# A change to a kernel

A Trainium2 kernel in raw Bass. Each change is traced through the code before it is run; then its result is given, and at the end why.

## The inputs

From the reference program:

~~~python
D_MODEL = 1024
BATCH = 1
SEQ = 1024
DEPTH = 1
GRID_W = 64
CTX_LEN = 256
N_MOD = 6
D_MIX = D_MODEL
D_REC = D_MIX // 2
REC_HEADS = 8
REC_HEAD_DIM = D_REC // REC_HEADS
CONV_W = 4
LRU_C = 8.0
D_POOL = D_MIX // 4
POOL_WINDOWS = (2, 4, 8, 16)
POOL_GROUP = D_POOL // len(POOL_WINDOWS)
D_FOUR = D_MIX - D_REC - D_POOL
FOUR_HEADS = 4
FOUR_HEAD_DIM = D_FOUR // FOUR_HEADS
D_IN = 2 * D_REC + D_POOL + D_FOUR
N_GROUPS = 4
EXPERTS_PER_GROUP = 4
N_EXPERTS = N_GROUPS * EXPERTS_PER_GROUP
TOP_K_EXPERT = 2
D_EXPERT = 512
EPS = 1e-6
kernel_name = 'hybrid_rglru_pool_fourier_hmoe_dit'
~~~

The reference program's inputs, by name, type and shape:

~~~text
x: float32 [1, 1024, 1024]
c: float32 [1, 1024]
ctx: float32 [1, 256, 1024]
c_ctx: float32 [1024]
mod_w: float32 [1, 1024, 6144]
mod_b: float32 [1, 6144]
norm_mix_g: float32 [1, 1024]
norm_ffn_g: float32 [1, 1024]
w_in: float32 [1, 1024, 1536]
conv_w: float32 [1, 4, 512]
conv_b: float32 [1, 512]
rec_gate_a_w: float32 [1, 2, 8, 64, 64]
rec_gate_a_b: float32 [1, 2, 512]
rec_gate_x_w: float32 [1, 2, 8, 64, 64]
rec_gate_x_b: float32 [1, 2, 512]
rec_lambda: float32 [1, 2, 512]
pool_w: float32 [1, 4, 64, 64]
pool_scale: float32 [1, 256]
fourier_w: float32 [1, 4, 64, 64]
w_out: float32 [1, 1024, 1024]
router_group_w: float32 [1, 1024, 4]
router_group_b: float32 [1, 4]
router_expert_w: float32 [1, 1024, 16]
router_expert_b: float32 [1, 16]
expert_w_gate: float32 [1, 16, 1024, 512]
expert_w_up: float32 [1, 16, 1024, 512]
expert_w_down: float32 [1, 16, 512, 1024]
final_norm_g: float32 [1024]
~~~

## The kernel

This version passes the check below. Parts that the changes do not touch are left out, as marked.

~~~python
from contextlib import ExitStack
import numpy as np
import concourse.bass as bass
from concourse import mybir
F32 = mybir.dt.float32
F32R = mybir.dt.float32r
BF16 = mybir.dt.bfloat16
I32 = mybir.dt.int32
ALU = mybir.AluOpType
ACT = mybir.ActivationFunctionType
AX = mybir.AxisListType
P = 128
D = 1024
KD = D // P
SEQ = 1024
NT = SEQ // P
CTX = 256
NC_ = CTX // P
ROWS, COLS = 16, 64
D_REC, D_POOL, D_FOUR = 512, 256, 256
D_IN = 2 * D_REC + D_POOL + D_FOUR
NI = D_REC // P
TOT = CTX + SEQ
HALF = 512
GRID_PAD = 8
NE, NG, EPG = 16, 4, 4
DE = 512
KE = DE // P
EPS = 1e-6
GELU_C = float(np.sqrt(2.0 / np.pi))
MAXT = SEQ * 2 // P + NE
TAB = MAXT + 2
NFLD = 5
CO = {}
# ... lines 35 to 40 left out
NCONST = _at
PV = {}
# ... lines 43 to 47 left out
NPV = _at
def constants():
    c = np.zeros((P, NCONST), np.float32)
    def put(name, value):
        c[:, CO[name][0]:CO[name][1]] = value
# ... lines 53 to 62 left out
        for half in range(2):
# ... lines 64 to 81 left out
def build(nc, x, c, ctx, c_ctx, mod_w, mod_b, norm_mix_g, norm_ffn_g, w_in, conv_w, conv_b, gate_a_w, gate_a_b,
          gate_x_w, gate_x_b, lam, pool_w, pool_scale, fourier_w, w_out, rg_w, rg_b, re_w, re_b, wg, wu, wd,
          final_g, consts, dft, out):
    xn_d = nc.dram_tensor("normed_rows", [SEQ, D], F32).ap()
    x1_d = nc.dram_tensor("mixed_rows", [SEQ, D], F32).ap()
    y_d = nc.dram_tensor("expert_rows", [MAXT, P, D], F32).ap()
    es = ExitStack()
    with es:
# ... lines 90 to 92 left out
        def at(name, shape, dt, off):
            size = int(np.prod(shape[1:])) * (2 if dt == BF16 else 4)
            assert base + off + size <= end, (name, base + off + size - end)
            free_at[0] = max(free_at[0], off + size)
            return nc.alloc_sbuf_tensor_at(name, list(shape), dt, offset=base + off)
        cursor = [0]
        def keep(name, shape, dt=F32):
            off = cursor[0]
            size = int(np.prod(shape[1:])) * (2 if dt == BF16 else 4)
            cursor[0] += (size + 31) // 32 * 32
            return at(name, shape, dt, off)
        def sem(name):
            return es.enter_context(nc.semaphore(name))
        bank = [es.enter_context(nc.psum_tensor(f"bank{i}", [P, HALF], F32)) for i in range(8)]
# ... lines 107 to 116 left out
        LG = keep("LG", [P, NT, NG + NE])
# ... lines 118 to 121 left out
        PHASE = cursor[0]
        def K(name):
            return cst[:, CO[name][0]:CO[name][1]]
        ident, ones = K("ident"), K("ones")
        def V(name, i=None):
            a, b = PV[name]
            return pv[:, a:b] if i is None else pv[:, a + i:a + i + 1]
        o = PHASE
        hT = at("hT", [P, KD, SEQ], F32, o)
        wout_sb = at("wout_sb", [P, KD, D], F32, o); o += 32768
        yT = at("yT", [P, KD, SEQ], F32, o)
        xt = at("xt", [P, NT, D], F32, o); o += 32768
        hTc = at("hTc", [P, KD, CTX], F32, o)
        scr = at("scr", [P, D], F32, o)
        shr = at("shr", [P, D], F32, o + 4096); o += 8192
        wring = at("wring", [P, 3, KD, P], F32, o); o += 12288
        dring = at("dring", [P, 3, SEQ], F32, o - 12288)
        mring = at("mring", [P, 2, KD, 256], F32, o)
        gff = at("gff", [P, D], F32, o); o += 16384
        macc = at("macc", [P, D], F32, o); o += 4096
        rec0 = o
        RH = [at(f"RH{d}", [P, TOT], F32, o + 5120 * d) for d in range(2)]
        IH = [at(f"IH{d}", [P, TOT], F32, o + 10240 + 5120 * d) for d in range(2)]
        AA = [at(f"AA{d}", [P, TOT], F32, o + 20480 + 5120 * d) for d in range(2)]
        Q = at("Q", [P, TOT], F32, o + 30720); o += 35840
        mrow = at("mrow", [2, 2 * D], F32, rec0)
        U = [at(f"U{d}", [P, TOT], F32, o + 5120 * d) for d in range(2)]; o += 10240
        ZPL = TOT + 6
# ... lines 150 to 169 left out
        NX = 3
# ... lines 171 to 175 left out
        WP = at("WP", [P, KE, 2, 3 * D], F32R, o); o += KE * 2 * 3 * D * 4
        raw = at("raw", [P, KE, 3 * D], F32, o); o += KE * 3 * D * 4
# ... lines 178 to 183 left out
        RK = at("RK", [P, NE, NT], F32, o); o += 512
        rkt = at("rkt", [P, NT], F32, o); o += 32
        RV = at("RV", [P, NE, NT, NFLD], BF16, o); o += 1280
# ... lines 187 to 191 left out
        R_ = {}
# ... lines 193 to 209 left out
        fx = at("fx", [P, NT, D], F32, PHASE + 98304)
# ... lines 211 to 214 left out
        s_mcol = sem("mod_rows_copied")
# ... lines 216 to 218 left out
        s_gb2 = sem("mix_gate_bias_in")
        s_gb5 = sem("ffn_gate_bias_in")
        s_gf = sem("final_gain_in")
        s_bd0 = sem("blockdiag_zeroed")
        s_mod = [sem(f"modw_in{n}") for n in range(4)]
        s_modu = sem("modw_used_by_pe")
        s_modv = sem("modw_used_by_dve")
        s_win = [sem(f"win_in{n}") for n in range(3)]
        s_dft = [sem(f"dft_in{n}") for n in range(3)]
        s_dftu = sem("dft_used")
        s_wout = sem("wout_in")
        s_zero = sem("zero_row")
        s_zero_d = sem("sums_zeroed")
        s_pvp = sem("params_transposed")
        s_pv = sem("params_ready")
        s_sil = sem("silu_tanh")
        s_silu = sem("silu_ready")
# ... lines 236 to 241 left out
        s_z = sem("z_ready")
# ... lines 243 to 249 left out
        s_y = sem("recurrent_done")
# ... lines 251 to 255 left out
        s_py = sem("pool_ready")
        s_csw = sem("csw_product")
        s_cswc = sem("csw_ready")
        s_fc = sem("dft_copied")
        s_fy = sem("fourier_ready")
# ... lines 261 to 289 left out
        s_logu = [sem(f"gate_up_split{j}") for j in range(KE)]
# ... lines 291 to 314 left out
        s_tpa = sem("h_ready_scalar")
        s_tpv = sem("h_ready_vector")
        s_hgu = sem("gate_up_hi")
        s_hdn = sem("down_hi")
        s_pch = sem("prepare_chain")
        s_fg = [sem(f"expert_rows_in{n}") for n in range(NT)]
        s_gb3 = sem("shift_bias_in")
        s_gb4 = sem("scale_bias_in")
        s_gff = sem("ffn_gain_in")
        s_fl = [sem(f"x1_back{n}") for n in range(2)]
        s_fx1 = sem("final_sum")
        s_fs = sem("final_square")
        s_fm = sem("final_mean")
        s_fr = sem("final_root")
        s_fo = sem("final_row")
        s_out = sem("out_stored")
        COLT = [("x", 0), ("g", 0), ("p", 0), ("x", 1), ("g", 1), ("p", 1), ("x", 2), ("g", 2), ("x", 3), ("g", 3),
                ("f", 0), ("f", 1)]
        OFF = {"x": 0, "g": D_REC, "p": 2 * D_REC, "f": 2 * D_REC + D_POOL}
        GATES_AFTER = {("p", 0): 0, ("p", 1): 1, ("g", 2): 2, ("g", 3): 3}
        UNITS = [(ct, part) for ct in COLT for part in ((("c",) if ct[0] == "x" else ()) + (0, 1))]
        UNIT = {u: n for n, u in enumerate(UNITS)}
        GPARTS = [(CTX, HALF), (CTX + HALF, HALF), (0, CTX)]
        GUNITS = [(i, d, g, q) for i in range(NI) for d in range(2) for g in range(2) for q in range(3)]
        NMC = 6 * D // 256
        MORD = (0, 1, 2, 5, 3, 4)
        mod_slot = lambda n: n % 4 if n < 2 * MCH else n % 2
        mod_fill = lambda n: n // 4 + 1 if n < 2 * MCH else 2 * MCH // 4 + (n - 2 * MCH) // 2 + 1
        XPARTS = (range(0, 2), range(2, 6), range(6, 10))
        MCH = D // 256
        block = es.enter_context(nc.Block())
        @block.sync
        def _(sp):
# ... lines 348 to 355 left out
            for name, src in prows:
                sp.dma_start(prow[PV[name][0]:PV[name][1], :], src).then_inc(s_prow, 16)
            xv = x[0].rearrange("(t p) d -> p t d", p=P)
            mv = mod_w[0].rearrange("(k p) n -> p k n", p=P)
            def load_mod(n):
                if 4 <= n < 2 * MCH + 2:
                    sp.wait_ge(s_modu, n - 3)
                if n >= 2 * MCH + 2:
                    sp.wait_ge(s_modv, n - 1 - 2 * MCH)
                a = MORD[n // MCH] * D + n % MCH * 256
                slot = mod_slot(n)
                sp.dma_start(mslot[slot], mv[:, :, a:a + 256]).then_inc(s_mod[slot], 16)
# ... lines 368 to 370 left out
            def load_win(n):
                if n >= 3:
                    sp.wait_ge(s_z, UNIT[(COLT[n - 3], 1)] + 1)
                a = OFF[COLT[n][0]] + COLT[n][1] * P
                sp.dma_start(wring[:, n % 3], wv[:, :, a:a + P]).then_inc(s_win[n % 3], 16)
# ... lines 376 to 392 left out
            sp.dma_start(g2[:], mod_b[0:1, 2 * D:3 * D].partition_broadcast(P).rearrange("p a n -> p (a n)"))\
                .then_inc(s_gb2, 16)
            sp.wait_ge(s_zero, 1)
            for r in range(NE, MAXT):
# ... lines 397 to 399 left out
            for n in range(3, len(COLT)):
# ... lines 401 to 403 left out
                        load_mod(mod_next)
                        mod_next += 1
                if n == 5:
                    sp.wait_ge(s_zero_d, 16 * (MAXT - NE))
                    sp.dma_start(g5[:], everywhere(mod_b[0:1, 5 * D:6 * D])).then_inc(s_gb5, 16)
            sp.dma_start(shr[:], everywhere(mod_b[0:1, 3 * D:4 * D])).then_inc(s_gb3, 16)
            sp.dma_start(scr[:], everywhere(mod_b[0:1, 4 * D:5 * D])).then_inc(s_gb4, 16)
            load_mod(NMC - 2)
            load_mod(NMC - 1)
            sp.wait_ge(s_z, len(UNITS))
            for k in range(NT):
                if k >= 3:
                    sp.wait_ge(s_dftu, k - 2)
                sp.dma_start(dring[:, k % 3], dft[k * P:(k + 1) * P, :]).then_inc(s_dft[k % 3], 16)
                if k == 2:
                    sp.wait_ge(s_modv, 4 * MCH)
                    sp.dma_start(gff[:], everywhere(norm_ffn_g[0:1])).then_inc(s_gff, 16)
            for half in range(2):
                sp.dma_start(wout_sb[:, 4 * half:4 * half + 4],
                             w_out[0].rearrange("(k p) n -> p k n", p=P)[:, 4 * half:4 * half + 4]).then_inc(s_wout, 16)
            sp.wait_ge(s_y, NI)
            for t in range(NX):
                sp.dma_start(xr[t][:], xv[:, t]).then_inc(s_xr[t], 16)
            x1v = x1_d.rearrange("(t p) d -> p t d", p=P)
            xnv = xn_d.rearrange("(t p) d -> p t d", p=P)
            for t in range(NT):
                sp.wait_ge(s_x1, t + 1)
                sp.dma_start(x1v[:, t], xr[t % NX][:]).then_inc(s_x1d[t % NX], 16)
                sp.wait_ge(s_xn, t + 1)
                sp.dma_start(xnv[:, t], xs[t % 2][:]).then_inc(s_xnd[t % 2], 16)
# ... lines 434 to 436 left out
            def load_gate_up(e, j):
                for g, w in enumerate((wg, wu)):
                    a = w[0, e] if isinstance(e, int) else w[0, e].rearrange("a k n -> (a k) n")
                    sp.dma_start(raw[:, j, g * D:(g + 1) * D].rearrange("p (k n) -> p k n", n=HALF),
                                 a[2 * P * j:2 * P * (j + 1), :].rearrange("(k p) n -> p k n", p=P)).then_inc(s_rgu[j], 16)
            def load_down(e, j):
                a = wd[0, e] if isinstance(e, int) else wd[0, e].rearrange("a h n -> (a h) n")
                sp.dma_start(raw[:, j, 2 * D:], a[j * P:(j + 1) * P, :]).then_inc(s_rdn[j], 16)
            sp.wait_ge(s_lg, NT)
            for n in range(NX):
# ... lines 447 to 454 left out
            with sp.Fori(1, NE) as e:
                for j in range(KE):
                    sp.wait_ge(s_logu[j], e)
                    load_gate_up(bass.ds(e, 1), j)
                for j in range(KE):
                    sp.wait_ge(s_lod[j], e)
                    load_down(bass.ds(e, 1), j)
            for j in range(KE):
                sp.wait_ge(s_logu[j], NE)
                sp.wait_ge(s_lod[j], NE)
            for h in range(2):
                sp.dma_start(fx[:, 4 * h:4 * h + 4], x1v[:, 4 * h:4 * h + 4]).then_inc(s_fl[h], 16)
            sp.dma_start(gfin[:], final_g.partition_broadcast(P)).then_inc(s_gf, 16)
            ov = out[0].rearrange("(t p) d -> p t d", p=P)
            for t in range(NT):
                sp.wait_ge(s_fo, t + 1)
                sp.dma_start(ov[:, t], fb[t][:]).then_inc(s_out, 16)
            sp.wait_ge(s_out, 16 * NT)
        @block.gpsimd
        def _(pool):
# ... lines 475 to 484 left out
            def link(ins):
                chain[0] += 1
                ins.then_inc(s_pc, 1)
                pool.wait_ge(s_pc, chain[0])
            def add(o_, a_, b_):
                return pool.tensor_tensor(o_, a_, b_, ALU.add)
            for m in range(2):
# ... lines 492 to 520 left out
                link(pool.tensor_tensor(C0[:, :, 0:COLS], C0[:, :, 0:COLS], icc.to_broadcast([P, ROWS, COLS]),
                                        ALU.mult))
                pool.tensor_tensor(z, C0[:, :, 0:COLS], z, ALU.subtract).then_inc(s_pd, 1)
            def hold(n):
                pool.wait_ge(s_held, n + 1)
                pool.tensor_tensor(held[:], held[:], held[:], ALU.mult).then_inc(s_held, 1)
            def split_down(e1, j):
                pool.wait_ge(s_hdn, 4 * e1 + j + 1)
                pool.tensor_tensor(WP[:, j, 1, 2 * D:], raw[:, j, 2 * D:], WP[:, j, 0, 2 * D:].bitcast(F32),
                                   ALU.subtract).then_inc(s_lod[j], 1)
            def gather(q):
                pool.wait_ge(s_ids, q + 1)
                if not isinstance(q, int):
                    hold(q - 2)
                pool.indirect_dma_start(out=xg[:], out_offset=None, in_=xn_d,
                                        in_offset=bass.IndirectOffsetOnAxis(ap=idg[:, 0:1], axis=0)).then_inc(s_xg, 16)
            for n in range(2):
                pool.wait_ge(s_xnd[n], 16 * (NT // 2))
            gather(0)
            pool.wait_ge(s_xgt, 2)
            gather(1)
            for j in range(KE):
                split_down(0, j)
            W = pool.value_load(tab[0:1, 3, 0:1], min_val=NE, max_val=MAXT)
            with pool.Fori(0, MAXT // 2) as it:
                with pool.If(2 * it < W):
                    for par in range(2):
                        s = 2 * it + par
                        L = pool.value_load(tab[0:1, 2, bass.ds(s, 1)], min_val=0, max_val=1)
# ... lines 550 to 568 left out
        def _(pe):
# ... lines 570 to 620 left out
            def gates(i):
                pe.wait_ge(s_conv, i + 1)
                for d in range(2):
                    for g in range(2):
                        for q, (a, w) in enumerate(GPARTS):
                            n = GUNITS.index((i, d, g, q))
                            if n >= 3:
                                pe.wait_ge(s_gu, n - 2)
                            pe.matmul(bank[4 + n % 3][:, 0:w], bdg[:, 2 * d + g, i, :], U[i % 2][:, a:a + w],
                                      start=True, stop=True).then_inc(s_g, 1)
            def mod_product(m, h):
                i = MORD.index(m) - 2
                pe.wait_ge(s_macc, i + 1)
                if i + h:
                    pe.wait_ge(s_mrow, 2 * i + h)
                pe.matmul(bank[7][:], ones, macc[:, h * HALF:(h + 1) * HALF], start=True,
                          stop=True).then_inc(s_m25, 1)
            MOD_AFTER = {3: [(2, 0)], 4: [(2, 1)], 6: [(5, 0)], 7: [(5, 1)], 8: [(3, 0)], 9: [(3, 1)],
# ... lines 639 to 646 left out
            NU = len(UNITS)
            pe.wait_ge(s_zu, NU)
            pe.wait_ge(s_pd, 2)
            for i in range(NT):
                u = NU + i
                pe.wait_ge(s_zu, u - 3)
                for m, zf in enumerate((zf0, zf1)):
                    mm = pe.matmul(bank[u % 4][:, m * 256:(m + 1) * 256], zf[:, i * P:(i + 1) * P], csw[:, m, :],
                                   start=True, stop=True)
                mm.then_inc(s_z, 1)
            pe.wait_ge(s_mrow, 8)
            pe.wait_ge(s_gu, len(GUNITS))
            for m in range(2):
                for h in range(2):
                    q = 2 * m + h
                    if q >= 2:
                        pe.wait_ge(s_py, q - 1)
                    pe.matmul(bank[6 + q % 2][:], wpb[:, m, :], yT[:, 4 + m, h * HALF:(h + 1) * HALF], start=True,
                              stop=True).then_inc(s_pm, 1)
            pe.wait_ge(s_zu, NU + NT)
            for k in range(NT):
                pe.wait_ge(s_dft[k % 3], 16 * (k // 3 + 1))
                for m in range(2):
                    pe.matmul(bank[4 + m][:, 0:1], Vf[:, k, m, 0:P], K("alt"), start=k == 0, stop=k == NT - 1)
                    pe.matmul(bank[m][:], Vf[:, k, m, 0:P], dring[:, k % 3, 0:HALF], start=k == 0, stop=k == NT - 1)
                    mm = pe.matmul(bank[2 + m][:], Vf[:, k, m, P:2 * P], dring[:, k % 3, HALF:], start=k == 0,
                                   stop=k == NT - 1)
                mm.then_inc(s_dftu, 1)
            pe.wait_ge(s_wout, 32)
            pe.wait_ge(s_y, NI)
            pe.wait_ge(s_py, 4)
            pe.wait_ge(s_fy, 2)
            def out_proj(t):
                for h in range(2):
                    u = 2 * t + h
                    if u >= 4:
                        pe.wait_ge(s_mixu, u - 3)
                    for k in range(KD):
                        mm = pe.matmul(bank[u % 4][:], yT[:, k, t * P:(t + 1) * P],
                                       wout_sb[:, k, h * HALF:(h + 1) * HALF], start=k == 0, stop=k == KD - 1)
                    mm.then_inc(s_mix, 1)
            def turn(t):
                pe.wait_ge(s_xn, t + 1)
                if t >= 1:
                    pe.wait_ge(s_h2, t)
                for k in range(KD):
                    mm = pe.transpose(bank[4 + k // 4][:, (k % 4) * P:(k % 4 + 1) * P], xs[t % 2][:, k * P:(k + 1) * P],
                                      ident)
                mm.then_inc(s_t2, 1)
            def logits(t):
                pe.wait_ge(s_h2, t + 1)
                if t >= 1:
                    pe.wait_ge(s_lg, t)
                for k in range(KD):
                    mm = pe.matmul(bank[6][:, 0:NG + NE], h2[:, k, :], rw[:, k, :], start=k == 0, stop=k == KD - 1)
                mm.then_inc(s_lgp, 1)
# ... lines 703 to 719 left out
            mm.then_inc(s_rk, 1)
            def slot_numbers(q, E1, first=False):
                pe.wait_ge(s_oh, q + 1)
                if not first or q:
                    pe.wait_ge(s_idf, q)
                for i in range(NT):
                    mm = pe.matmul(bank[2][:, 0:NFLD], oh[:, i, :],
                                   RV[:, E1, i, :] if isinstance(E1, int) else
                                   RV[:, bass.ds(E1, 1), i, :].rearrange("p a n -> p (a n)"),
                                   start=i == 0, stop=i == NT - 1)
                mm.then_inc(s_idx, 1)
            def turn_rows(q, r):
                if r == 0:
                    pe.wait_ge(s_xg, 16 * q + 16)
                for k in range(4):
                    kk = 4 * r + k
                    mm = pe.transpose(bank[(3, 6)[r]][:, k * P:(k + 1) * P], xg[:, kk * P:(kk + 1) * P], ident)
                mm.then_inc(s_xgt, 1)
# ... lines 738 to 751 left out
            def turn_hidden(s, h):
                pe.wait_ge(s_hid, 2 * s + h + 1)
                for j in range(2 * h, 2 * h + 2):
                    mm = pe.transpose(bank[(7, 0)[h]][:, j * P:(j + 1) * P], sg[:, j * P:(j + 1) * P], ident)
                mm.then_inc(s_hT, 1)
# ... lines 757 to 771 left out
            W = pe.value_load(tab[0:1, 3, 0:1], min_val=NE, max_val=MAXT)
# ... lines 773 to 775 left out
            with pe.Fori(0, MAXT // 2) as it:
                with pe.If(2 * it < W):
                    for par in range(2):
                        s = 2 * it + par
                        E = pe.value_load(tab[0:1, 0, bass.ds(s, 1)], min_val=0, max_val=NE - 1)
# ... lines 781 to 794 left out
        def _(act):
            A_ = act.activation
# ... lines 797 to 801 left out
            act.wait_ge(s_lam, 1)
            A_(lamw[:, 1], lamw[:, 0], ACT.Exp, scale=-1.0).then_inc(s_lame, 1)
            for b, tiles in enumerate(XPARTS):
                if b < 2:
                    act.wait_ge(s_modu, 2 * b + 2)
                    act.dma_start(xt[:, 4 * b:4 * b + 4], xv[:, 4 * b:4 * b + 4]).then_inc(s_x[b + 1], 16)
                act.wait_ge(s_x[b], 16)
                for t in tiles:
                    src = ctxt[:, t] if t < NC_ else xt[:, t - NC_]
                    if t >= 2:
                        act.wait_ge(s_ss, t - 1)
                    A_(AA[t % 2][:, 0:D], src, ACT.Square, accum_out=stat[:, t:t + 1]).then_inc(s_ss, 1)
                act.wait_ge(s_ms, b + 1)
                cols = stat[:, tiles[0]:tiles[-1] + 1]
                A_(cols, cols, ACT.Sqrt).then_inc(s_sq, 1)
            for b in range(4):
                act.wait_ge(s_modu, 2 * b + 2)
                A_(mrow[:, b * HALF:(b + 1) * HALF], bank[b][0:2, :], ACT.Copy).then_inc(s_mcol, 1)
            def h_unit(n):
                part = n // KD
                k = n % KD
                g = 1 if part == 0 else 0
                dst = hTc[:, k, :] if part == 0 else hT[:, k, (part - 1) * HALF:part * HALF]
                return k, g, dst, bank[n % 4][:, 0:CTX if part == 0 else HALF]
            act.wait_ge(s_scsh, 1)
            for n in range(0, 3 * KD, 2):
                k, g, dst, src = h_unit(n)
                act.wait_ge(s_tpe, n + 1)
                A_(dst, src, ACT.Identity, scale=sc_mix[:, k, g:g + 1], bias=sh_mix[:, k, g:g + 1]).then_inc(s_tpa, 1)
            act.wait_ge(s_csw, 1)
            A_(csw[:].rearrange("p m n -> p (m n)"), bank[7][:], ACT.Copy).then_inc(s_cswc, 1)
            def take_x(i):
                if i == 0:
# ... lines 835 to 837 left out
                if i >= 2:
                    act.wait_ge(s_y, i - 1)
                for part in ("c", 0, 1):
                    u = UNIT[(("x", i), part)]
                    act.wait_ge(s_z, u + 1)
                    w = CTX if part == "c" else HALF
                    zo = 2 if part == "c" else CTX + 5 + part * HALF
# ... lines 845 to 848 left out
            def take_g(i):
                if i >= 2:
                    act.wait_ge(s_y, i - 1)
                if i >= 1:
                    act.wait_ge(s_gel, i)
                for part in (0, 1):
                    u = UNIT[(("g", i), part)]
                    act.wait_ge(s_z, u + 1)
                    A_(gz[i % 2][:, part * HALF:(part + 1) * HALF], bank[u % 4][:], ACT.Copy)
                    A_(gt[:, part * HALF:(part + 1) * HALF], bank[u % 4][:], ACT.Square).then_inc(s_zu, 1)
            def gelu_tanh(i):
                act.wait_ge(s_gp, i + 1)
                A_(gt[:], gt[:], ACT.Tanh, scale=GELU_C).then_inc(s_gth, 1)
            def take_p(m):
                for part in (0, 1):
                    u = UNIT[(("p", m), part)]
                    act.wait_ge(s_z, u + 1)
                    A_(yT[:, 4 + m, part * HALF:(part + 1) * HALF], bank[u % 4][:], ACT.Copy).then_inc(s_zu, 1)
            def take_f(m):
                if m == 0:
                    act.wait_ge(s_m25, 8)
                else:
                    act.wait_ge(s_conv, NI)
                for part in (0, 1):
                    u = UNIT[(("f", m), part)]
                    act.wait_ge(s_z, u + 1)
                    A_((zf0, zf1)[m][:, part * HALF:(part + 1) * HALF], bank[u % 4][:], ACT.Copy).then_inc(s_zu, 1)
# ... lines 876 to 892 left out
            def rec_root(i):
                for d in range(2):
                    act.wait_ge(s_rm, 2 * i + d + 1)
                    A_(RH[d][:], RH[d][:], ACT.Sqrt, scale=0.25).then_inc(s_rr, 1)
# ... lines 897 to 920 left out
            NU = len(UNITS)
            for i in range(NT):
                act.wait_ge(s_z, NU + i + 1)
                A_(Vf[:, i].rearrange("p m n -> p (m n)"), bank[(NU + i) % 4][:], ACT.Copy).then_inc(s_zu, 1)
            for q in range(4):
                m, h = q // 2, q % 2
                act.wait_ge(s_pm, q + 1)
                A_(yT[:, 4 + m, h * HALF:(h + 1) * HALF], bank[6 + q % 2][:], ACT.Copy, scale=V("psc", m)).then_inc(s_py, 1)
            act.wait_ge(s_dftu, NT)
            act.wait_ge(s_y, NI)
            for m in range(2):
                A_((gt, Q)[m][:, 0:HALF], bank[m][:], ACT.Copy).then_inc(s_fc, 1)
            for t in range(NT):
                act.wait_ge(s_x1, t + 1)
                A_(xm[t % 2][:], xr[t % NX][:], ACT.Square, accum_out=stat[:, 10 + t:11 + t]).then_inc(s_ss2, 1)
                act.wait_ge(s_ms2, t + 1)
                A_(stat[:, 18 + t:19 + t], stat[:, 10 + t:11 + t], ACT.Sqrt).then_inc(s_rt2, 1)
                act.wait_ge(s_t2, t + 1)
                if t >= 1:
# ... lines 940 to 947 left out
            def hi_gate_up(e1, j):
                act.wait_ge(s_rgu[j], 32 * e1 + 32)
                A_(WP[:, j, 0, 0:2 * D], raw[:, j, 0:2 * D], ACT.Copy).then_inc(s_hgu, 1)
            def hi_down(e1, j):
                act.wait_ge(s_rdn[j], 16 * e1 + 16)
                A_(WP[:, j, 0, 2 * D:], raw[:, j, 2 * D:], ACT.Copy).then_inc(s_hdn, 1)
            def hi_rows(q, p2, r):
                act.wait_ge(s_xgt, 2 * q + r + 1)
                A_(xp[:, p2, 0, 4 * r:4 * r + 4, :], bank[(3, 6)[r]][:].rearrange("p (k n) -> p k n", n=P),
                   ACT.Copy).then_inc(s_xgh, 1)
            for n in range(2):
                act.sem_inc(s_ys[n], 16)
# ... lines 960 to 966 left out
            W = act.value_load(tab[0:1, 3, 0:1], min_val=NE, max_val=MAXT)
            with act.Fori(0, MAXT // 2) as it:
                with act.If(2 * it < W):
                    for par in range(2):
                        s = 2 * it + par
                        L = act.value_load(tab[0:1, 2, bass.ds(s, 1)], min_val=0, max_val=1)
# ... lines 973 to 1003 left out
        def _(dve):
            chain = [0]
            def link(ins):
                chain[0] += 1
                ins.then_inc(s_dv, 1)
                dve.wait_ge(s_dv, chain[0])
# ... lines 1010 to 1063 left out
            def conv(i):
                dve.wait_ge(s_zu, UNIT[(("x", i), 1)] + 1)
                for a, b, w in ((0, 0, CTX), (CTX, CTX + 3, SEQ)):
                    u = U[i % 2][:, a:a + w]
                    for tap in (0, 1, 3):
                        ins = stt(out=u, in0=zpad[:, b + tap:b + tap + w], scalar=V("convw", tap * NI + i), in1=u,
                                  op0=ALU.mult, op1=ALU.add)
                        if tap != 3:
                            link(ins)
                ins.then_inc(s_conv, 1)
            def gelu_poly(i):
                dve.wait_ge(s_zu, UNIT[(("g", i), 1)] + 1)
                link(ts(gt[:], gt[:], 0.044715, 1.0, ALU.mult, ALU.add))
                tt(gt[:], gt[:], gz[i % 2][:], ALU.mult).then_inc(s_gp, 1)
            def gelu_end(i):
                dve.wait_ge(s_gth, i + 1)
                stt(out=gz[i % 2][:], in0=gt[:], scalar=1.0, in1=gz[i % 2][:], op0=ALU.add,
                    op1=ALU.mult).then_inc(s_gel, 1)
            def rec_input(i):
                for d in range(2):
                    dve.wait_ge(s_ra, 2 * i + d + 1)
                    stt(out=IH[d][:], in0=IH[d][:], scalar=1.0, in1=U[i % 2][:], op0=ALU.add, op1=ALU.mult)
                    if d:
                        dve.wait_ge(s_rm, 2 * i + 1)
                    link(tt(Q[:], AA[d][:], AA[d][:], ALU.mult))
                    stt(out=RH[d][:], in0=Q[:], scalar=1.0, in1=RH[d][:], op0=ALU.add, op1=ALU.mult).then_inc(s_rm, 1)
            def rec_scan(i):
                for d in range(2):
                    dve.wait_ge(s_rr, 2 * i + d + 1)
                    link(tt(IH[d][:], IH[d][:], RH[d][:], ALU.mult))
                    if d == 0:
                        link(dve.tensor_tensor_scan(RH[0][:], AA[0][:], IH[0][:], 0.0, ALU.mult, ALU.add))
                    else:
                        r = lambda b_, lo, hi: b_[:, lo:hi][:, ::-1]
                        link(dve.tensor_tensor_scan(r(RH[1], 0, CTX), r(AA[1], 0, CTX), r(IH[1], 0, CTX), 0.0,
                                                    ALU.mult, ALU.add))
                        link(dve.tensor_tensor_scan(r(RH[1], CTX, TOT), r(AA[1], CTX, TOT), r(IH[1], CTX, TOT),
                                                    RH[1][:, 0:1], ALU.mult, ALU.add))
                link(tt(RH[0][:, CTX:], RH[0][:, CTX:], RH[1][:, CTX:], ALU.add))
                stt(out=yT[:, i, :], in0=gz[i % 2][:], scalar=0.5, in1=RH[0][:, CTX:], op0=ALU.mult,
                    op1=ALU.mult).then_inc(s_y, 1)
            def mod_sums(m):
                for q in range(MCH):
                    n = MORD.index(m) * MCH + q
                    dve.wait_ge(s_mod[mod_slot(n)], 16 * mod_fill(n))
                    dst = macc[:, q * 256:(q + 1) * 256]
                    for k in range(KD):
                        ck = silu_c[:, 0, k:k + 1]
                        if k == 0:
                            link(ts(dst, mring[:, n % 2, k, :], ck, None, ALU.mult))
                        else:
                            ins = stt(out=dst, in0=mring[:, n % 2, k, :], scalar=ck, in1=dst, op0=ALU.mult,
                                      op1=ALU.add)
                            if k < KD - 1:
                                link(ins)
                    ins.then_inc(s_modv, 1)
                    dve.wait_ge(s_modv, n + 1 - 2 * MCH)
                dve.memset(stat[:, 62:63], 0.0).then_inc(s_macc, 1)
            def mod_end(m, h):
                i = MORD.index(m) - 2
                g = {2: g2, 5: g5, 3: shr, 4: scr}[m]
                dve.wait_ge({2: s_gb2, 5: s_gb5, 3: s_gb3, 4: s_gb4}[m], 16)
                dve.wait_ge(s_m25, 2 * i + h + 1)
                tt(g[:, h * HALF:(h + 1) * HALF], g[:, h * HALF:(h + 1) * HALF], bank[7][:], ALU.add).then_inc(s_mrow, 1)
                if (m, h) == (4, 1):
                    dve.wait_ge(s_mrow, 8)
                    dve.wait_ge(s_gff, 16)
                    link(stt(out=scr[:], in0=scr[:], scalar=1.0, in1=gff[:], op0=ALU.add, op1=ALU.mult))
            conv(0)
            gelu_poly(0)
            mod_sums(2)
            gelu_end(0)
            rec_input(0)
            for i, (m, m_next) in enumerate(((2, 5), (5, 3), (3, 4))):
# ... lines 1138 to 1142 left out
                mod_sums(m_next)
                gelu_end(i + 1)
                rec_input(i + 1)
            rec_scan(3)
            mod_end(4, 0)
            mod_end(4, 1)
            for m in range(2):
                dve.wait_ge(s_fc, m + 1)
                cs = (gt, Q)[m]
                tt(yT[:, 6 + m, 0:HALF], cs[:, 0:HALF], bank[2 + m][:], ALU.add)
                tt(yT[:, 6 + m, HALF + 1:SEQ][:, ::-1], cs[:, 1:HALF], bank[2 + m][:, 1:HALF], ALU.subtract)
                dve.tensor_copy(yT[:, 6 + m, HALF:HALF + 1], bank[4 + m][:, 0:1]).then_inc(s_fy, 1)
            for t in range(NT + 1):
                if t < NT:
                    xb, tmp = xr[t % NX], xm[t % 2]
                    dve.wait_ge(s_xr[t % NX], 16 * (t // NX + 1))
                    for h in range(2):
                        dve.wait_ge(s_mix, 2 * t + h + 1)
                        tt(tmp[:, h * HALF:(h + 1) * HALF], bank[(2 * t + h) % 4][:], g2[:, h * HALF:(h + 1) * HALF],
# ... lines 1162 to 1183 left out
            def b4(a):
                return a.unsqueeze(2).to_broadcast([P, NT, 4])
            def first_max(src, mx, hot, key, km):
                link(dve.tensor_reduce(mx, src, AX.X, ALU.max))
                link(tt(key, src, b4(mx), ALU.is_equal))
                link(tt(key, key, f4, ALU.mult))
                link(dve.tensor_reduce(km, key, AX.X, ALU.max))
                link(tt(hot, key, b4(km), ALU.is_equal))
# ... lines 1192 to 1277 left out
            def lo_gate_up(e1, j):
                dve.wait_ge(s_hgu, 4 * e1 + j + 1)
                tt(WP[:, j, 1, 0:2 * D], raw[:, j, 0:2 * D], WP[:, j, 0, 0:2 * D].bitcast(F32),
                   ALU.subtract).then_inc(s_logu[j], 1)
            NLINK = 2
            def plink(q, ins, k):
                ins.then_inc(s_pch, 1)
                dve.wait_ge(s_pch, NLINK * q + k)
            def prepare_slots(q, E1, T1):
                rk1 = RK[:, E1, :] if isinstance(E1, int) else RK[:, bass.ds(E1, 1), :].rearrange("p a n -> p (a n)")
                s0 = K("slot0")[:, 0:1] if isinstance(T1, int) else K("slot0")[:, bass.ds(T1, 1)]
                plink(q, ts(rkt[:], rk1, s0, None, ALU.subtract), 1)
                if not isinstance(q, int) or q:
                    dve.wait_ge(s_idx, q)
                tt(oh[:], K("iota").unsqueeze(1).to_broadcast([P, NT, P]),
                   rkt[:].unsqueeze(2).to_broadcast([P, NT, P]), ALU.is_equal).then_inc(s_oh, 1)
            def slot_ids(q):
                dve.wait_ge(s_idx, q + 1)
                if not isinstance(q, int) or q:
                    dve.wait_ge(s_pch, NLINK * q)
                dve.tensor_copy(idf[:, 0:NFLD], bank[2][:, 0:NFLD]).then_inc(s_idf, 1)
                dve.wait_ge(s_idf, q + 1)
                if not isinstance(q, int) or q:
                    dve.wait_ge(s_xg, 16 * q)
                tt(idg[:], idf[:, 0:1], idf[:, 1:2], ALU.add).then_inc(s_ids, 1)
            def slot_gates(q, p2):
                dve.tensor_reduce(gcol[:, p2], idf[:, 2:5], AX.X, ALU.add).then_inc(s_pch, 1)
            def lo_rows(q, p2, r):
                dve.wait_ge(s_xgh, 2 * q + r + 1)
                tt(xp[:, p2, 1, 4 * r:4 * r + 4, :], bank[(3, 6)[r]][:].rearrange("p (k n) -> p k n", n=P),
                   xp[:, p2, 0, 4 * r:4 * r + 4, :].bitcast(F32), ALU.subtract).then_inc(s_xgr, 1)
            dve.sem_inc(s_ye, 2)
            E1 = dve.value_load(tab[0:1, 0, 1:2], min_val=0, max_val=NE - 1)
            T1 = dve.value_load(tab[0:1, 1, 1:2], min_val=0, max_val=TAB - 1)
            prepare_slots(0, 0, 0)
            slot_ids(0)
            slot_gates(0, 0)
            prepare_slots(1, E1, T1)
            slot_ids(1)
            slot_gates(1, 1)
            for j in range(KE):
                lo_gate_up(0, j)
            for r in range(2):
                lo_rows(0, 0, r)
            W = dve.value_load(tab[0:1, 3, 0:1], min_val=NE, max_val=MAXT)
            with dve.Fori(0, MAXT // 2) as it:
                with dve.If(2 * it < W):
                    for par in range(2):
                        s = 2 * it + par
                        L = dve.value_load(tab[0:1, 2, bass.ds(s, 1)], min_val=0, max_val=1)
                        E1 = dve.value_load(tab[0:1, 0, bass.ds(s + 1, 1)], min_val=0, max_val=NE - 1)
# ... lines 1329 to 1343 left out
                        for h in range(2):
                            dve.wait_ge(s_hfr, 2 * s + h + 1)
                            tt(hp[:, 1, 2 * h:2 * h + 2, :],
                               bank[(7, 0)[h]][:, h * 2 * P:(h + 1) * 2 * P].rearrange("p (k n) -> p k n", n=P),
                               hp[:, 0, 2 * h:2 * h + 2, :].bitcast(F32), ALU.subtract).then_inc(s_hps, 1)
                        for r in range(2):
                            lo_rows(s + 1, 1 - par, r)
# ... lines 1351 to 1356 left out
                        for h in range(2):
                            hs = slice(h * HALF, (h + 1) * HALF)
                            stt(out=ysc[:, par, hs], in0=bank[4 + h][:], scalar=gcol[:, par, 0:1], in1=g5[:, hs],
                                op0=ALU.mult, op1=ALU.mult).then_inc(s_ye, 1)
                        dve.wait_ge(s_ye, 2 * s + 4)
                        slot_gates(s + 2, par)
            for h in range(2):
                dve.wait_ge(s_fl[h], 16)
            dve.wait_ge(s_gf, 16)
            def final_sum(t):
                dve.wait_ge(s_fg[t], 32)
                link(tt(fa[t][:], fa[t][:], fb[t][:], ALU.add))
                tt(fx[:, t], fx[:, t], fa[t][:], ALU.add).then_inc(s_fx1, 1)
            def final_row(t):
                dve.wait_ge(s_fs, t + 1)
                ts(stat[:, 28 + t:29 + t], stat[:, 28 + t:29 + t], 1.0 / D, EPS, ALU.mult, ALU.add).then_inc(s_fm, 1)
                dve.wait_ge(s_fr, t + 1)
                link(dve.reciprocal(stat[:, 36 + t:37 + t], stat[:, 36 + t:37 + t]))
                stt(out=fb[t][:], in0=fx[:, t], scalar=stat[:, 36 + t:37 + t], in1=gfin[:], op0=ALU.mult,
                    op1=ALU.mult).then_inc(s_fo, 1)
# ... lines 1377 to 1381 left out
_INS = ["x", "c", "ctx", "c_ctx", "mod_w", "mod_b", "norm_mix_g", "norm_ffn_g", "w_in", "conv_w", "conv_b",
# ... lines 1383 to 1385 left out
def kernel(**inputs):
# ... lines 1387 to 1391 left out
    for name in _INS + ["consts", "dft"]:
        a = {"consts": packed, "dft": dft}[name] if name in ("consts", "dft") else np.ascontiguousarray(inputs[name])
        arrays[f"in_{name}"] = a
        args.append(nc.dram_tensor(f"in_{name}", a.shape, mybir.dt.from_np(a.dtype), kind="ExternalInput").ap())
    args.append(nc.dram_tensor("result", (1, SEQ, D), F32, kind="ExternalOutput").ap())
# ... lines 1397 to 1400 left out
~~~

## The check

Each version is built for the chip and then run in the instruction-level simulator with its race detector on. The run must end, and the outputs must be finite and agree with the reference within bounds. A version can fail by a data race, a semaphore race, a deadlock, NaN or inf, wrong values, a read of memory that it has not written, or a refusal by the build. The simulator fills memory that was never written with NaN and refuses most reads of bytes that still belong to an earlier tile. The race detector takes semaphore waits and drains, with what follows from them, as order. Queue order serves between TensorE's matmuls and transposes, except in the row-tile case below; on another engine it does not order a compute instruction's write after an earlier compute instruction's read, whatever the distance. It also counts as data races, when nothing orders them, two engines on one PSUM bank and 32-partition quadrant, reads included; two matmuls from different row tiles of one tiling mode into one bank and quadrant; and two Pool instructions in which different Q7 cores both read or both write the same 16 partitions, the cores being counted from each operand's start partition. A wait on an engine's compute instruction covers its earlier compute instructions. Most reads of SBUF or PSUM bytes last written under another tensor's name are refused, padding included.

## Change 1, to the kernel above

~~~diff
--- before.py
+++ after.py
@@ -140,6 +140,10 @@
         gff = at("gff", [P, D], F32, o); o += 16384
         macc = at("macc", [P, D], F32, o); o += 4096
         rec0 = o
+        w_hi = at("w_hi", [P, KD, D], F32R, PHASE + 73728)
+        y_hi = at("y_hi", [P, KD, SEQ], F32R, rec0 + 35840)
+        w_lo = at("w_lo", [P, KD, D], F32R, PHASE)
+        y_lo = at("y_lo", [P, KD, SEQ], F32R, PHASE + 32768)
         RH = [at(f"RH{d}", [P, TOT], F32, o + 5120 * d) for d in range(2)]
         IH = [at(f"IH{d}", [P, TOT], F32, o + 10240 + 5120 * d) for d in range(2)]
         AA = [at(f"AA{d}", [P, TOT], F32, o + 20480 + 5120 * d) for d in range(2)]
@@ -226,7 +230,8 @@
         s_win = [sem(f"win_in{n}") for n in range(3)]
         s_dft = [sem(f"dft_in{n}") for n in range(3)]
         s_dftu = sem("dft_used")
-        s_wout = sem("wout_in")
+        s_wout = [sem(f"wout_in{n}") for n in range(2)]
+        s_sph, s_spl, s_scr = sem("split_hi"), sem("split_lo"), sem("ffn_scale_ready")
         s_zero = sem("zero_row")
         s_zero_d = sem("sums_zeroed")
         s_pvp = sem("params_transposed")
@@ -318,16 +323,19 @@
         s_hdn = sem("down_hi")
         s_pch = sem("prepare_chain")
         s_fg = [sem(f"expert_rows_in{n}") for n in range(NT)]
-        s_gb3 = sem("shift_bias_in")
-        s_gb4 = sem("scale_bias_in")
+        s_gb3 = sem("shift_scale_bias_in")
         s_gff = sem("ffn_gain_in")
-        s_fl = [sem(f"x1_back{n}") for n in range(2)]
+        s_fl = sem("x1_back")
         s_fx1 = sem("final_sum")
         s_fs = sem("final_square")
         s_fm = sem("final_mean")
         s_fr = sem("final_root")
         s_fo = sem("final_row")
         s_out = sem("out_stored")
+        SPLIT = [("w", 4), ("w", 5), ("w", 6), ("w", 7), ("y", 0), ("y", 1), ("y", 2), ("y", 3), ("w", 3), ("y", 4),
+                 ("w", 0), ("w", 1), ("w", 2), ("y", 5), ("y", 6), ("y", 7)]
+        EARLY = 10
+        K_ORDER = (4, 3, 0, 1, 2, 5, 6, 7)
         COLT = [("x", 0), ("g", 0), ("p", 0), ("x", 1), ("g", 1), ("p", 1), ("x", 2), ("g", 2), ("x", 3), ("g", 3),
                 ("f", 0), ("f", 1)]
         OFF = {"x": 0, "g": D_REC, "p": 2 * D_REC, "f": 2 * D_REC + D_POOL}
@@ -407,7 +415,7 @@
                     sp.wait_ge(s_zero_d, 16 * (MAXT - NE))
                     sp.dma_start(g5[:], everywhere(mod_b[0:1, 5 * D:6 * D])).then_inc(s_gb5, 16)
             sp.dma_start(shr[:], everywhere(mod_b[0:1, 3 * D:4 * D])).then_inc(s_gb3, 16)
-            sp.dma_start(scr[:], everywhere(mod_b[0:1, 4 * D:5 * D])).then_inc(s_gb4, 16)
+            sp.dma_start(scr[:], everywhere(mod_b[0:1, 4 * D:5 * D])).then_inc(s_gb3, 16)
             load_mod(NMC - 2)
             load_mod(NMC - 1)
             sp.wait_ge(s_z, len(UNITS))
@@ -415,12 +423,13 @@
                 if k >= 3:
                     sp.wait_ge(s_dftu, k - 2)
                 sp.dma_start(dring[:, k % 3], dft[k * P:(k + 1) * P, :]).then_inc(s_dft[k % 3], 16)
+                if k in (2, 3):
+                    h = 3 - k
+                    sp.dma_start(wout_sb[:, 4 * h:4 * h + 4],
+                                 w_out[0].rearrange("(k p) n -> p k n", p=P)[:, 4 * h:4 * h + 4]).then_inc(s_wout[h], 16)
                 if k == 2:
                     sp.wait_ge(s_modv, 4 * MCH)
                     sp.dma_start(gff[:], everywhere(norm_ffn_g[0:1])).then_inc(s_gff, 16)
-            for half in range(2):
-                sp.dma_start(wout_sb[:, 4 * half:4 * half + 4],
-                             w_out[0].rearrange("(k p) n -> p k n", p=P)[:, 4 * half:4 * half + 4]).then_inc(s_wout, 16)
             sp.wait_ge(s_y, NI)
             for t in range(NX):
                 sp.dma_start(xr[t][:], xv[:, t]).then_inc(s_xr[t], 16)
@@ -463,7 +472,7 @@
                 sp.wait_ge(s_logu[j], NE)
                 sp.wait_ge(s_lod[j], NE)
             for h in range(2):
-                sp.dma_start(fx[:, 4 * h:4 * h + 4], x1v[:, 4 * h:4 * h + 4]).then_inc(s_fl[h], 16)
+                sp.dma_start(fx[:, 4 * h:4 * h + 4], x1v[:, 4 * h:4 * h + 4]).then_inc(s_fl, 16)
             sp.dma_start(gfin[:], final_g.partition_broadcast(P)).then_inc(s_gf, 16)
             ov = out[0].rearrange("(t p) d -> p t d", p=P)
             for t in range(NT):
@@ -534,6 +543,10 @@
                     hold(q - 2)
                 pool.indirect_dma_start(out=xg[:], out_offset=None, in_=xn_d,
                                         in_offset=bass.IndirectOffsetOnAxis(ap=idg[:, 0:1], axis=0)).then_inc(s_xg, 16)
+            for j in range(2):
+                pool.wait_ge(s_hgu, j + 1)
+                pool.tensor_tensor(WP[:, j, 1, 0:2 * D], raw[:, j, 0:2 * D], WP[:, j, 0, 0:2 * D].bitcast(F32),
+                                   ALU.subtract).then_inc(s_logu[j], 1)
             for n in range(2):
                 pool.wait_ge(s_xnd[n], 16 * (NT // 2))
             gather(0)
@@ -672,18 +685,21 @@
                     mm = pe.matmul(bank[2 + m][:], Vf[:, k, m, P:2 * P], dring[:, k % 3, HALF:], start=k == 0,
                                    stop=k == NT - 1)
                 mm.then_inc(s_dftu, 1)
-            pe.wait_ge(s_wout, 32)
-            pe.wait_ge(s_y, NI)
-            pe.wait_ge(s_py, 4)
-            pe.wait_ge(s_fy, 2)
             def out_proj(t):
                 for h in range(2):
                     u = 2 * t + h
                     if u >= 4:
                         pe.wait_ge(s_mixu, u - 3)
-                    for k in range(KD):
-                        mm = pe.matmul(bank[u % 4][:], yT[:, k, t * P:(t + 1) * P],
-                                       wout_sb[:, k, h * HALF:(h + 1) * HALF], start=k == 0, stop=k == KD - 1)
+                    if u == 0:
+                        pe.wait_ge(s_fc, 1)
+                    for i, k in enumerate(K_ORDER):
+                        if u == 0:
+                            pe.wait_ge(s_spl, 1 + max(SPLIT.index(("w", k)), SPLIT.index(("y", k))))
+                        cols, toks = slice(h * HALF, (h + 1) * HALF), slice(t * P, (t + 1) * P)
+                        pe.matmul(bank[u % 4][:], y_hi[:, k, toks], w_hi[:, k, cols], start=i == 0, stop=False)
+                        pe.matmul(bank[u % 4][:], y_hi[:, k, toks], w_lo[:, k, cols], start=False, stop=False)
+                        mm = pe.matmul(bank[u % 4][:], y_lo[:, k, toks], w_hi[:, k, cols], start=False,
+                                       stop=i == KD - 1)
                     mm.then_inc(s_mix, 1)
             def turn(t):
                 pe.wait_ge(s_xn, t + 1)
@@ -805,6 +821,10 @@
                 if b < 2:
                     act.wait_ge(s_modu, 2 * b + 2)
                     act.dma_start(xt[:, 4 * b:4 * b + 4], xv[:, 4 * b:4 * b + 4]).then_inc(s_x[b + 1], 16)
+                else:
+                    for q in range(4):
+                        act.wait_ge(s_modu, 2 * q + 2)
+                        A_(mrow[:, q * HALF:(q + 1) * HALF], bank[q][0:2, :], ACT.Copy).then_inc(s_mcol, 1)
                 act.wait_ge(s_x[b], 16)
                 for t in tiles:
                     src = ctxt[:, t] if t < NC_ else xt[:, t - NC_]
@@ -814,9 +834,6 @@
                 act.wait_ge(s_ms, b + 1)
                 cols = stat[:, tiles[0]:tiles[-1] + 1]
                 A_(cols, cols, ACT.Sqrt).then_inc(s_sq, 1)
-            for b in range(4):
-                act.wait_ge(s_modu, 2 * b + 2)
-                A_(mrow[:, b * HALF:(b + 1) * HALF], bank[b][0:2, :], ACT.Copy).then_inc(s_mcol, 1)
             def h_unit(n):
                 part = n // KD
                 k = n % KD
@@ -926,10 +943,28 @@
                 m, h = q // 2, q % 2
                 act.wait_ge(s_pm, q + 1)
                 A_(yT[:, 4 + m, h * HALF:(h + 1) * HALF], bank[6 + q % 2][:], ACT.Copy, scale=V("psc", m)).then_inc(s_py, 1)
+            def split_hi(i):
+                what, k = SPLIT[i]
+                if what == "w":
+                    act.wait_ge(s_wout[k // 4], 16)
+                    if k >= 3:
+                        act.wait_ge(s_scr, 1)
+                    A_(w_hi[:, k, :], wout_sb[:, k, :], ACT.Copy).then_inc(s_sph, 1)
+                else:
+                    if 4 <= k < 6:
+                        act.wait_ge(s_py, 2 * (k - 4) + 2)
+                    if k >= 5:
+                        act.wait_ge(s_fy, 2)
+                    A_(y_hi[:, k, :], yT[:, k, :], ACT.Copy).then_inc(s_sph, 1)
+            act.wait_ge(s_y, NI)
+            act.wait_ge(s_z, NU + NT)
+            for i in range(EARLY):
+                split_hi(i)
             act.wait_ge(s_dftu, NT)
-            act.wait_ge(s_y, NI)
             for m in range(2):
                 A_((gt, Q)[m][:, 0:HALF], bank[m][:], ACT.Copy).then_inc(s_fc, 1)
+            for i in range(EARLY, 2 * KD):
+                split_hi(i)
             for t in range(NT):
                 act.wait_ge(s_x1, t + 1)
                 A_(xm[t % 2][:], xr[t % NX][:], ACT.Square, accum_out=stat[:, 10 + t:11 + t]).then_inc(s_ss2, 1)
@@ -1122,13 +1157,13 @@
             def mod_end(m, h):
                 i = MORD.index(m) - 2
                 g = {2: g2, 5: g5, 3: shr, 4: scr}[m]
-                dve.wait_ge({2: s_gb2, 5: s_gb5, 3: s_gb3, 4: s_gb4}[m], 16)
+                dve.wait_ge({2: s_gb2, 5: s_gb5, 3: s_gb3, 4: s_gb3}[m], 16 if m in (2, 5) else 32)
                 dve.wait_ge(s_m25, 2 * i + h + 1)
                 tt(g[:, h * HALF:(h + 1) * HALF], g[:, h * HALF:(h + 1) * HALF], bank[7][:], ALU.add).then_inc(s_mrow, 1)
                 if (m, h) == (4, 1):
                     dve.wait_ge(s_mrow, 8)
                     dve.wait_ge(s_gff, 16)
-                    link(stt(out=scr[:], in0=scr[:], scalar=1.0, in1=gff[:], op0=ALU.add, op1=ALU.mult))
+                    stt(out=scr[:], in0=scr[:], scalar=1.0, in1=gff[:], op0=ALU.add, op1=ALU.mult).then_inc(s_scr, 1)
             conv(0)
             gelu_poly(0)
             mod_sums(2)
@@ -1146,12 +1181,21 @@
             rec_scan(3)
             mod_end(4, 0)
             mod_end(4, 1)
+            def split_lo(i):
+                what, k = SPLIT[i]
+                src, hi, lo = (wout_sb, w_hi, w_lo) if what == "w" else (yT, y_hi, y_lo)
+                dve.wait_ge(s_sph, i + 1)
+                tt(lo[:, k, :], src[:, k, :], hi[:, k, :].bitcast(F32), ALU.subtract).then_inc(s_spl, 1)
+            for i in range(EARLY):
+                split_lo(i)
             for m in range(2):
                 dve.wait_ge(s_fc, m + 1)
                 cs = (gt, Q)[m]
                 tt(yT[:, 6 + m, 0:HALF], cs[:, 0:HALF], bank[2 + m][:], ALU.add)
                 tt(yT[:, 6 + m, HALF + 1:SEQ][:, ::-1], cs[:, 1:HALF], bank[2 + m][:, 1:HALF], ALU.subtract)
                 dve.tensor_copy(yT[:, 6 + m, HALF:HALF + 1], bank[4 + m][:, 0:1]).then_inc(s_fy, 1)
+            for i in range(EARLY, 2 * KD):
+                split_lo(i)
             for t in range(NT + 1):
                 if t < NT:
                     xb, tmp = xr[t % NX], xm[t % 2]
@@ -1313,12 +1357,12 @@
             slot_ids(0)
             slot_gates(0, 0)
             prepare_slots(1, E1, T1)
+            lo_gate_up(0, 2)
             slot_ids(1)
             slot_gates(1, 1)
-            for j in range(KE):
-                lo_gate_up(0, j)
             for r in range(2):
                 lo_rows(0, 0, r)
+            lo_gate_up(0, 3)
             W = dve.value_load(tab[0:1, 3, 0:1], min_val=NE, max_val=MAXT)
             with dve.Fori(0, MAXT // 2) as it:
                 with dve.If(2 * it < W):
@@ -1360,8 +1404,7 @@
                                 op0=ALU.mult, op1=ALU.mult).then_inc(s_ye, 1)
                         dve.wait_ge(s_ye, 2 * s + 4)
                         slot_gates(s + 2, par)
-            for h in range(2):
-                dve.wait_ge(s_fl[h], 16)
+            dve.wait_ge(s_fl, 32)
             dve.wait_ge(s_gf, 16)
             def final_sum(t):
                 dve.wait_ge(s_fg[t], 32)
~~~

### Trace

1. Hunks in diff order.
   - New F32R tensors: w_hi at PHASE+73728, y_hi at rec0+35840, w_lo over wout_sb, y_lo over yT.
   - s_wout becomes two semaphores; s_sph, s_spl and s_scr are new; s_gb4 folds into s_gb3 and s_fl becomes one.
   - SPLIT, EARLY=10 and K_ORDER appear.
   - SP loads wout halves at k=2 (half 1) and k=3 (half 0).
   - Pool does gate/up splits j=0,1 before gather(0).
   - PE out_proj becomes three F32R products per k, gated by s_fc and s_spl.
   - ACT copies mrow inside b=2 and gains split_hi.
   - DVE gains split_lo; scr signals s_scr; lo_gate_up(0,2) and (0,3) move.

2. Offsets from PHASE: wout_sb 0, yT 32768, scr 65536, shr 69632, dring 73728, mring and gff 86016, macc 102400, rec0 106496. w_hi spans 73728 to 106496. Its k=0,1,2 fall on dring slots 0,1,2; k=3 on gff; k=3..6 on mring; k=7 on macc. y_hi starts where U starts (rec0+35840), past RH, IH, AA and Q. The declarations after U are left out.

3. Can split_hi overwrite a live part of the w_hi range? Entries 0..3 (w4..w7) and 8 (w3) run `act.wait_ge(s_scr, 1)`. The stt carrying s_scr reads gff and comes on DVE after every mod_sums read of mring and after both mod_end(4) halves, which waited for s_m25 up to 8, the last PE read of macc. A wait on an engine's compute instruction covers its earlier compute instructions. If zf0 sits on macc, as take_f(0)'s `s_m25, 8` suggests, its PE readers are covered by `act.wait_ge(s_z, NU + NT)`. Entries 10..12 (w0..w2) run after `act.wait_ge(s_dftu, NT)`, which ends all dring reads.

4. y_hi: y0 covers U from byte 0, y2 bytes 8192 to 12288, y4 16384 to 20480. U readers are DVE conv and rec_input and the PE gates, all behind `act.wait_ge(s_y, NI)`, as are gz's last reads in rec_scan(3). PE reads of zf end at s_z NU+NT. gt is still needed by the Fourier sums, and y5..y7 run `act.wait_ge(s_fy, 2)`. Q lies below y_hi. Whether Vf or xr lies under y0..y4 is in omitted declarations and cannot be settled here.

5. Is the earlier wout load safe? Half 1 is issued after `sp.wait_ge(s_z, len(UNITS))`, so PE has finished with hT. Half 0 follows s_dftu ≥ 1. Could Vf share this space? The old code loaded both halves after only s_dftu 5, with steps 5..7 still reading Vf, so a Vf there would already have been overwritten. The two halves have separate semaphores, each waited at 16, so the Trainium skill's warning about two DMAs sharing one count does not bite.

6. Does w3's wait for s_wout[0] close a cycle? SP at k=2 waits s_modv 16, which DVE reaches in mod_sums. At k=3 it waits s_dftu 1. PE reaches that after s_mrow 8, the s_py waits and s_zu NU+NT, all delivered by ACT before split_hi(0). DVE's mod_end(4,1) needs s_gff, issued at SP's k=2 without any split. ACT's s_y 4 comes from DVE's rec_scan(3). The chain runs forward.

7. split_lo hand trip. i=0: DVE waits s_sph 1, reads wout_sb[4] and w_hi[4], writes w_lo[4] at the same addresses within one instruction. ACT has already read wout_sb[4]. i=9 (y4): ACT waited s_py 2, so PE has finished reading yT[4] for both halves; DVE waits s_sph 10. i=15 (y7): ACT waited s_fy 2, attached to the last tensor_copy, so yT[7] is complete under its own name. Later tensors read are w_hi, w_lo, y_hi and y_lo, each written under that name.

8. The scr stt lost its link. Is DVE's later read of scr ordered? split_lo(0) waits s_sph 1; ACT incremented it only after s_scr 1. The completion reaches DVE through ACT.

9. out_proj(0), u=0, bank 0. `pe.wait_ge(s_fc, 1)` ends ACT's read of bank 0. K_ORDER waits on s_spl are 10 (k=4), 9, 11, 12, 13, 14, 15, 16. By the last, ACT has passed s_fy 2, so bank 1 (ACT) and banks 2, 3, 4 and 5 (DVE) are drained before u=1 and the turns; s_py 4 likewise frees banks 6 and 7. The removed s_wout, s_y, s_py and s_fy waits are all implied. u=4 keeps s_mixu ≥ 1. Only the first product has start=True and only the 24th stop=True, so each 512-column bank holds one group. Both operands are F32R, written rounded by ACT or DVE. Omitted lo×lo is second order.

10. mrow move: at b=2 ACT waits s_modu 2,4,6,8, copies banks 0..3 to rec0..+8192, clear of AA at rec0+20480. Load 7 needs s_modu 4, and the x DMA for block 2 was issued at b=1. No printed line makes s_modu depend on block 2's statistics.

11. Shared counts: s_gb3 and s_fl each collect two DMAs, and DVE waits only for 32, both issued with no wait between them depending on DVE. A total of 32 requires both.

12. Pool splits: do s_logu waits admit different increments? `sp.wait_ge(s_logu[0], 1)` could be met by Pool or by DVE's second-expert split. The latter needs s_hgu 5, hence s_rgu[0] 64, hence a load issued after that very wait. So Pool's comes first. Memory: raw is loaded after s_lg NT, and ACT waits s_rgu, so Pool's write to WP bytes 12288 and 36864 onward follows all PE reads of w_lo and y_lo. All operands are SBUF and full 128 partitions, legal on GpSimd.

13. Does Pool waiting s_hgu 2 before gather(0) stall? ACT must run hi_gate_up(0,0) and (0,1) before hi_rows(0), whose s_xgt depends on gather(0). ACT's call order there is left out. DVE's lo_gate_up(0,2) before slot_ids(1) needs ACT's hi_gate_up(0,2). In printed lines s_hgu depends only on s_rgu. lo_gate_up(0,3) after lo_rows(0) feeds PE's later gate_up by its own s_logu[3].

14. y_hi ends at PHASE+175104; raw at 98304 overlaps w_hi and y_hi only after s_lg NT. Raw's first readers wait for their DMA.

15. No fault follows from the printed lines. The riskiest access is split_hi writing w_hi over mring, gff and macc while the Fourier products still run; `act.wait_ge(s_scr, 1)` with `act.wait_ge(s_z, NU + NT)` closes it. Remaining doubt sits in omitted layout and ACT's prologue order. The forecast is a pass.

Verdict before the run: it passes the check (chance of passing: 80 in 100).

### Result

The version passed the check.

## Why change 1 passed

A near version failed with a data race:

~~~text
PsumBankConflict: PSUM bank conflict (core 0): Activation READ(bank0) and the earlier PE WRITE(bank0) both use PSUM bank 0, partitions 0-31, and nothing orders them: the earlier instruction is PE instruction #515 and engine Activation is only synchronized with PE instructions through #513.
Prior Instruction I-1433 :  PE Matmult out=[dt.float32@bank0_set:[[512, 128], [1, 512]]] in=[dt.float32r@w_lo_78_set+4096:[[8192, 128], [1, 512]], dt.float32r@y_hi_77_set+4096:[[8192, 128], [1, 128]]] start_tensor_calc=False stop_tensor_calc=False tile_size=(128, 128) tile_position=(0, 0) 
[cut]
~~~

From that version to this one:

~~~diff
--- before.py
+++ after.py
@@ -691,4 +691,6 @@
                     if u >= 4:
                         pe.wait_ge(s_mixu, u - 3)
+                    if u == 0:
+                        pe.wait_ge(s_fc, 1)
                     for i, k in enumerate(K_ORDER):
                         if u == 0:
~~~

The tightest place is PSUM bank 0 at the start of `out_proj(0)`. ACT finishes its first ten splits, then waits `s_dftu` for NT and copies `bank[0]` into `gt`. PE's first waits in K_ORDER are `s_spl` 10 for k=4 and 9 for k=3, both met by those early splits, so they say nothing about that copy.

`pe.wait_ge(s_fc, 1)` supplies the order: the first `s_fc` increment sits on the bank 0 copy.

The near version lacks only that wait. Its message pairs an ACT read of bank0 with PE #515, a `y_hi` by `w_lo` product. ACT was synchronized through #513, likely the last Fourier product, through `s_dftu`. The deciding rule, that two engines on one bank and quadrant need an order, is in the check and in the Trainium skill's PSUM page, which calls the collision a hardware error on trn2.

Bank 1 needs no extra wait: u=1 follows `s_spl` 16, hence `split_hi` of y7 and its `s_fy` 2, which DVE signals only after `s_fc` 2. The kernel before the change had `pe.wait_ge(s_fy, 2)` ahead of all of `out_proj`, covering both banks. Neither version's chip behaviour was run.

The trace in hindsight. The forecast was right. Step 9 decided it: "`pe.wait_ge(s_fc, 1)` ends ACT's read of bank 0", followed by the `s_spl` waits 10, 9, 11, 12, 13, 14, 15, 16, which recount correctly, and by the chain through `s_fy` for the other banks. Step 15 named a different access as riskiest.

Step 6 is wrong on one point: `s_mrow` is raised by DVE in `mod_end`, not delivered by ACT. Those increments wait for no split, so its conclusion stands. 

Step 3 guessed the place of `zf0`; step 4 left Vf and xr open; step 13 rested on ACT's left-out call order; steps 12 and 14 assumed where WP and raw start, which left-out lines set. The pass settles these doubts for the simulator only.

To carry over. When a broad wait before a matmul group is replaced by waits per operand, check separately that the accumulator bank's previous reader on another engine is finished; operands being ready does not show that the bank is free.
